# Expert-loop staging: combine-weight product split from its transpose, a separate slot for gathered tokens, and a later gate-row setup

A Trainium2 kernel in Tile, reviewed for correctness before it was run.

## The reference

~~~python
import math
import jax, jax.numpy as jnp
from jax import lax
import numpy as np
D_MODEL = 1024
BATCH = 1
SEQ = 256
DEPTH = 1
GRID_W = 64
CTX_LEN = 256
D_MIX = D_MODEL
D_FOURIER = D_MIX // 4
FOURIER_GROUPS = 4
D_FG = D_FOURIER // FOURIER_GROUPS
HEAD_DIM = 64
NA_HEADS = (D_MIX // 2) // HEAD_DIM
D_NA = NA_HEADS * HEAD_DIM
D_CONV = D_MIX - D_FOURIER - D_NA
CONV_WIDTH = 3
D_IN_PROJ = D_FOURIER + 3 * D_NA + 3 * D_CONV
NA_KH = 8
NA_KW = 16
NA_QB = 16
NA_KB = 32
N_GROUPS = 4
EXPERTS_PER_GROUP = 8
N_EXPERTS = N_GROUPS * EXPERTS_PER_GROUP
TOP_K = 2
D_EXPERT = 512
EPS = 1e-6
NEG_INF = -1e30
kernel_name = "hybrid_fourier_natten_shortconv_hmoe_dit"
def rms_norm(x, gain):
    xf = x.astype(jnp.float32)
    y = xf * lax.rsqrt(jnp.mean(xf * xf, axis=-1, keepdims=True) + EPS)
    return (y * gain.astype(jnp.float32)).astype(x.dtype)
def split_in(u):
    o = [D_FOURIER, D_FOURIER + D_NA, D_FOURIER + 2 * D_NA, D_FOURIER + 3 * D_NA,
         D_FOURIER + 3 * D_NA + D_CONV, D_FOURIER + 3 * D_NA + 2 * D_CONV]
    f, q, k, v, gb, gc, h = jnp.split(u, o, axis=-1)
    heads = lambda t: t.reshape(*t.shape[:-1], NA_HEADS, HEAD_DIM)
    return f, heads(q), heads(k), heads(v), gb, gc, h
def fourier_mix(f):
    b, n, _ = f.shape
    fg = f.reshape(b, n, FOURIER_GROUPS, D_FG).astype(jnp.float32)
    out = jnp.fft.fft2(fg, axes=(1, 3), norm="ortho").real
    return out.reshape(b, n, D_FOURIER).astype(f.dtype)
def short_conv(h, w):
    return lax.conv_general_dilated(
        h, w[:, None, :].astype(h.dtype), window_strides=(1,), padding=((1, 1),),
        dimension_numbers=("NWC", "WIO", "NWC"), feature_group_count=h.shape[-1])
def na_latent(q, k, v, kc, vc, rpb):
    b, n, h, dh = q.shape
    rows = n // GRID_W
    kh = min(NA_KH, rows)
    ncb = GRID_W // NA_QB
    r = jnp.arange(rows)
    row_start = jnp.clip(r - kh // 2, 0, rows - kh)
    row_idx = row_start[:, None] + jnp.arange(kh)[None, :]
    cols = jnp.arange(GRID_W)
    col_start = jnp.clip(cols - NA_KW // 2, 0, GRID_W - NA_KW)
    band_start = jnp.clip(col_start[::NA_QB], 0, GRID_W - NA_KB)
    band_idx = band_start[:, None] + jnp.arange(NA_KB)[None, :]
    qcol = cols.reshape(ncb, NA_QB)
    qcs = col_start.reshape(ncb, NA_QB)
    kcol = band_idx[:, None, :]
    valid = (kcol >= qcs[..., None]) & (kcol < qcs[..., None] + NA_KW)
    roff = row_idx - r[:, None] + (NA_KH - 1)
    coff = jnp.clip(kcol - qcol[..., None] + (NA_KW - 1), 0, 2 * NA_KW - 2)
    bias = rpb[:, roff[:, None, None, :, None], coff[None, :, :, None, :]]
    qg = q.reshape(b, rows, ncb, NA_QB, h, dh)
    kg = k.reshape(b, rows, GRID_W, h, dh)
    vg = v.reshape(b, rows, GRID_W, h, dh)
    ri = row_idx[:, :, None, None]
    ci = band_idx[None, None]
    kb = kg[:, ri, ci]
    vb = vg[:, ri, ci]
    s_loc = jnp.einsum("brcqhd,brkcjhd->bhrcqkj", qg, kb).astype(jnp.float32)
    s_loc = jnp.where(valid[:, :, None, :], s_loc + bias.astype(jnp.float32), NEG_INF)
    s_ctx = jnp.einsum("brcqhd,blhd->bhrcql", qg, kc).astype(jnp.float32)
    kj = kh * NA_KB
    s = jnp.concatenate([s_loc.reshape(*s_loc.shape[:5], kj), s_ctx], axis=-1)
    p = jax.nn.softmax(s, axis=-1).astype(v.dtype)
    p_loc = p[..., :kj].reshape(s_loc.shape)
    p_ctx = p[..., kj:]
    o = (jnp.einsum("bhrcqkj,brkcjhd->brcqhd", p_loc, vb)
         + jnp.einsum("bhrcql,blhd->brcqhd", p_ctx, vc))
    return o.reshape(b, n, h * dh)
def na_context(qc, kc, vc):
    s = jnp.einsum("blhd,bmhd->bhlm", qc, kc).astype(jnp.float32)
    p = jax.nn.softmax(s, axis=-1).astype(vc.dtype)
    o = jnp.einsum("bhlm,bmhd->blhd", p, vc)
    return o.reshape(*o.shape[:2], D_NA)
def mix_out(f, attn, conv, w_fourier, w_out):
    return jnp.concatenate([fourier_mix(f) @ w_fourier, attn, conv], axis=-1) @ w_out
def hier_moe(t, w_rg, b_rg, w_re, b_re, w_gate, w_up, w_down):
    n_tok = t.shape[0]
    g_logits = (t @ w_rg + b_rg).astype(jnp.float32)
    g_prob = jax.nn.softmax(g_logits, axis=-1)
    g_idx = jnp.argmax(g_logits, axis=-1)
    g_w = jnp.take_along_axis(g_prob, g_idx[:, None], axis=-1)
    e_logits = (t @ w_re + b_re).astype(jnp.float32).reshape(n_tok, N_GROUPS, EXPERTS_PER_GROUP)
    e_sel = jnp.take_along_axis(e_logits, g_idx[:, None, None], axis=1)[:, 0]
    top_v, top_i = lax.top_k(e_sel, TOP_K)
    pair_w = g_w * jax.nn.softmax(top_v, axis=-1)
    expert_id = g_idx[:, None] * EXPERTS_PER_GROUP + top_i
    combine = jnp.sum(jax.nn.one_hot(expert_id, N_EXPERTS, dtype=jnp.float32)
                      * pair_w[..., None], axis=1).astype(t.dtype)
    y = jnp.zeros_like(t)
    for e in range(N_EXPERTS):
        he = jax.nn.silu(t @ w_gate[e]) * (t @ w_up[e])
        y = y + combine[:, e:e + 1] * (he @ w_down[e])
    return y
def trunk_layer(x, xc, mod_x, mod_c, norm1, norm2, w_in, w_fourier, w_conv, rpb, w_out,
                w_rg, b_rg, w_re, b_re, w_gate, w_up, w_down, last):
    b, n, d = x.shape
    l = xc.shape[1]
    sh1, sc1, g1, sh2, sc2, g2 = jnp.split(mod_x[:, None, :], 6, axis=-1)
    csh1, csc1, cg1, csh2, csc2, cg2 = jnp.split(mod_c, 6, axis=-1)
    scale = 1.0 / math.sqrt(HEAD_DIM)
    ux = (rms_norm(x, norm1) * (1 + sc1) + sh1) @ w_in
    uc = (rms_norm(xc, norm1) * (1 + csc1) + csh1) @ w_in
    fx, qx, kx, vx, bx, cx, hx = split_in(ux)
    fc, qc, kc, vc, bc, cc, hc = split_in(uc)
    attn_x = na_latent(qx * scale, kx, vx, kc, vc, rpb)
    conv_x = bx * short_conv(cx * hx, w_conv)
    x = x + g1 * mix_out(fx, attn_x, conv_x, w_fourier, w_out)
    if not last:
        attn_c = na_context(qc * scale, kc, vc)
        conv_c = bc * short_conv(cc * hc, w_conv)
        xc = xc + cg1 * mix_out(fc, attn_c, conv_c, w_fourier, w_out)
    hx2 = rms_norm(x, norm2) * (1 + sc2) + sh2
    if last:
        y = hier_moe(hx2.reshape(-1, d), w_rg, b_rg, w_re, b_re, w_gate, w_up, w_down)
        x = x + g2 * y.reshape(b, n, d)
    else:
        hc2 = rms_norm(xc, norm2) * (1 + csc2) + csh2
        tok = jnp.concatenate([hx2.reshape(-1, d), hc2.reshape(-1, d)], axis=0)
        y = hier_moe(tok, w_rg, b_rg, w_re, b_re, w_gate, w_up, w_down)
        x = x + g2 * y[:b * n].reshape(b, n, d)
        xc = xc + cg2 * y[b * n:].reshape(b, l, d)
    return x, xc
def setup_inputs(seed: int = 0) -> dict:
    key = jax.random.key(seed)
    ks = jax.random.split(key, 24)
    d = D_MODEL
    nrm = lambda k, shape, s: jax.random.normal(k, shape, jnp.float32) * s
    return {
        "x": nrm(ks[0], (BATCH, SEQ, d), 1.0),
        "c": nrm(ks[1], (BATCH, d), 1.0),
        "ctx": nrm(ks[2], (BATCH, CTX_LEN, d), 1.0),
        "c_ctx": nrm(ks[3], (d,), 1.0),
        "w_ada": nrm(ks[4], (DEPTH, d, 6 * d), 0.5 * d ** -0.5),
        "b_ada": nrm(ks[5], (DEPTH, 6 * d), 0.02),
        "norm1": 1.0 + nrm(ks[6], (DEPTH, d), 0.05),
        "norm2": 1.0 + nrm(ks[7], (DEPTH, d), 0.05),
        "w_in": nrm(ks[8], (DEPTH, d, D_IN_PROJ), d ** -0.5),
        "w_fourier": nrm(ks[9], (DEPTH, D_FOURIER, D_FOURIER), D_FOURIER ** -0.5),
        "w_conv": nrm(ks[10], (DEPTH, CONV_WIDTH, D_CONV), CONV_WIDTH ** -0.5),
        "rpb": nrm(ks[11], (DEPTH, NA_HEADS, 2 * NA_KH - 1, 2 * NA_KW - 1), 0.1),
        "w_out": nrm(ks[12], (DEPTH, D_MIX, d), D_MIX ** -0.5),
        "w_rg": nrm(ks[13], (DEPTH, d, N_GROUPS), d ** -0.5),
        "b_rg": nrm(ks[14], (DEPTH, N_GROUPS), 0.01),
        "w_re": nrm(ks[15], (DEPTH, d, N_EXPERTS), d ** -0.5),
        "b_re": nrm(ks[16], (DEPTH, N_EXPERTS), 0.01),
        "w_gate": nrm(ks[17], (DEPTH, N_EXPERTS, d, D_EXPERT), d ** -0.5),
        "w_up": nrm(ks[18], (DEPTH, N_EXPERTS, d, D_EXPERT), d ** -0.5),
        "w_down": nrm(ks[19], (DEPTH, N_EXPERTS, D_EXPERT, d), D_EXPERT ** -0.5),
        "norm_final": 1.0 + nrm(ks[20], (d,), 0.05),
    }
def reference(x, c, ctx, c_ctx, w_ada, b_ada, norm1, norm2, w_in, w_fourier, w_conv, rpb,
              w_out, w_rg, b_rg, w_re, b_re, w_gate, w_up, w_down, norm_final):
    xc = ctx
    sc = jax.nn.silu(c)
    scc = jax.nn.silu(c_ctx)
    for li in range(DEPTH):
        mod_x = sc @ w_ada[li] + b_ada[li]
        mod_c = scc @ w_ada[li] + b_ada[li]
        x, xc = trunk_layer(x, xc, mod_x, mod_c, norm1[li], norm2[li], w_in[li], w_fourier[li],
                            w_conv[li], rpb[li], w_out[li], w_rg[li], b_rg[li], w_re[li],
                            b_re[li], w_gate[li], w_up[li], w_down[li], li == DEPTH - 1)
    return rms_norm(x, norm_final)
_drawn_inputs = setup_inputs
def setup_inputs(seed=0):
    import zlib
    import numpy as np
    out = dict(_drawn_inputs(seed))
    spreads = {}
    factors = {'norm2': 2.891, 'rpb': 8.0, 'b_rg': 8.0, 'b_re': 5.854}
    for name, (base, spread) in spreads.items():
        noise = np.random.default_rng([zlib.crc32(name.encode()), seed]).standard_normal(out[name].shape)
        drawn = base * np.exp(spread * noise) if base else spread * noise
        out[name] = __import__('jax').numpy.asarray(drawn.astype(out[name].dtype))
    for name, factor in factors.items():
        out[name] = (out[name] * factor).astype(out[name].dtype)
    return out
~~~

## The kernel before

This version passed the check below.

Parts that the change does not touch are left out, as marked.

~~~python
import math
from contextlib import ExitStack
from functools import partial
from itertools import product
import numpy as np
import concourse.bass as bass
import concourse.tile as tile
from concourse import mybir
from concourse.masks import make_identity
from concourse._compat import with_exitstack
F32 = mybir.dt.float32
F32R = mybir.dt.float32r
BF16 = mybir.dt.bfloat16
I32 = mybir.dt.int32
U32 = mybir.dt.uint32
AF = mybir.ActivationFunctionType
OP = mybir.AluOpType
AX = mybir.AxisListType
PSUM = bass.MemoryType.PSUM
P = 128
D = 1024
SEQ = 256
NJ = D // P
HEADS = 8
DH = 64
GW = 64
ROWS = SEQ // GW
KW = 16
NG, EPG = 4, 8
NE = NG * EPG
DE = 512
CAP = 32
EPS = 1e-6
NEG = -1e30
OFF = 1000.0
PIECES = ((0, 0, 256), (1, 0, 256), (2, 0, 256), (3, 0, 128), (3, 128, 256))
NSLAB = 10
MIX = (0, 1, 6, 7, 2, 3, 4, 5)
ORDER = (0, 1, 4, 2, 3, 5, 6, 7)
CA = {}
# ... lines 41 to 45 left out
CA_W = _n
CB = {}
# ... lines 48 to 51 left out
CB_W = _n
STEPS = """
# ... lines 54 to 67 left out
def tile_kernel(ctx: ExitStack, tc: tile.TileContext, x, cx, small_a, small_b, b_g1, b_g2, w_ada, w_in, w_out, w_gu, w_dn, out):
    nc = tc.nc
    PE, DVE, ACT, POOL, SP = nc.tensor, nc.vector, nc.scalar, nc.gpsimd, nc.sync
    ctx.enter_context(tc.manual_schedule())
    keep = ctx.enter_context(tc.tile_pool(name="keep", bufs=1, side="left"))
    slabs = ctx.enter_context(tc.tile_pool(name="slabs", bufs=1, side="left"))
    pro = ctx.enter_context(ExitStack())
    pp = pro.enter_context(tc.tile_pool(name="pre", bufs=1, side="right"))
    ps = pro.enter_context(tc.tile_pool(name="ps", bufs=1, space=PSUM))
    def blk(i, n=P):
        return slice(i * n, (i + 1) * n)
    live = set()
    more = []
    def take(name, dt=F32):
        if more and more[-1] is None:
            more[-1] = name
            return more[0].tile([P, 4096], dt, name=name, tag="slab", bufs=1)
        assert len(live) < NSLAB, sorted(live)
        live.add(name)
        return slabs.tile([P, 4096], dt, name=name, tag="slab", bufs=NSLAB)
    def hold(name, dt=F32):
        t = take(name, dt)
        POOL.tensor_copy(t[:, 0:1], zero)
        return t
    queue = []
    for c in range(4):
# ... lines 94 to 102 left out
    def pump():
        while queue:
# ... lines 105 to 107 left out
            if not (kind in ("ctx", "g2") or name in live):
                if NSLAB == len(live) and (not more or more[-1]):
                    return
                loaded[kind, i] = take(name)
            queue.pop()
# ... lines 113 to 119 left out
            elif kind == "g2":
                SP.dma_start(rg[0:P:32, :], src)
            elif kind == "dn" and i == NE - 1:
                v = [w.rearrange("p (q k f) -> p q k f", q=4, k=4) for w in (loaded[kind, i], src)]
# ... lines 124 to 137 left out
    xs = keep.tile([P, 2, D], F32, name="xs")
    sa = keep.tile([P, CA_W], F32, name="sa")
    rg = sa[:, 0:256]
    SP.dma_start(sa, small_a)
    for t in range(2):
# ... lines 143 to 162 left out
    acc = pp.tile([P, 2048], F32, name="acc")
    pump()
    ident = keep.tile([P, P], F32, name="ident")
    make_identity(nc, ident)
    ones = keep.tile([P, P], F32, name="ones")
    DVE.memset(ones, 1.0)
    onesb = keep.tile([P, P], BF16, name="onesb")
    DVE.memset(onesb, 1.0)
    cst = keep.tile([P, 8], F32, name="cst")
# ... lines 172 to 177 left out
    iota_e = keep.tile([P, NE], F32, name="iota_e")
    POOL.iota(iota_e, pattern=[[1, NE]], base=0, channel_multiplier=0, allow_small_or_imprecise_dtypes=True)
    iota_r = keep.tile([P, CAP], F32, name="iota_r")
    POOL.tensor_scalar(iota_r, iota_e[:, 0:CAP], -OFF, None, op0=OP.add)
    trib = keep.tile([P, P], BF16, name="trib")
# ... lines 183 to 186 left out
    def normalise(src):
        for s in range(2):
            st = pp.tile([P, 2], F32, name="st", bufs=2)
# ... lines 190 to 192 left out
    def transposed():
        for s in range(2):
            for h in range(2):
                pt = ps.tile([P, 4, P], F32, name="b", tag="b", bufs=8)
                for j in range(4):
                    PE.transpose(pt[:, j, :], xnb[s][:, blk(4 * h + j)], ident)
                (ACT.copy if h else DVE.tensor_copy)(ut[:, 4 * h:4 * h + 4, s * P:(s + 1) * P], pt)
    ACT.activation(sct[:, :, 0], sa[:, CA["c"]], AF.Silu)
    ACT.activation(sct[:, :, 1], sa[:, CA["cc"]], AF.Silu)
    scx = keep.tile([P, NJ], F32, name="scx")
    DVE.tensor_copy(scx, sct[:, :, 0])
    step = {}
    def at(name):
        def put(f):
            step[name] = f
            return f
        return put
    def each(form, *ranges):
        def put(f):
            for k in product(*ranges):
                step[form.format(*k)] = partial(f, *k)
            return f
        return put
    held = {}
    def bank(shape=(P, 512), key=None):
        b = ps.tile(list(shape), F32, name="b", tag="b", bufs=8)
        if key is not None:
            held[key] = b
        return b
    g8 = slab_a[0:96, 3328:3392].bitcast(BF16)
    rpb3 = slab_a[0:96, 3392:3420].bitcast(BF16)
# ... lines 224 to 240 left out
    def _(g):
        pb = bank((64, 8, 64), ("band", g))
        for i in range(8):
            ck = 8 * g + i
            PE.matmul(pb[:, i, 0:56], g8[:, 63 - ck:127 - ck], rpb3, start=True, stop=True)
    def banded(rl, g):
        src = held["band", g][:, :, 0:56].rearrange("p c (h r) -> p h r c", r=7)
# ... lines 248 to 265 left out
    def _(c):
        ACT.copy(rq[c % 2], held["ar", c][:, 0:128])
    def columns(key, r, n):
        pt = bank((P, n // P, P), key)
        for cb in range(n // P):
            PE.transpose(pt[:, cb, :], r[:, cb * P:(cb + 1) * P], ident)
    def column(key):
        return held[key].rearrange("p c (q r) -> p r q c", q=4)
    @each("fc{}", range(4))
    def _(c):
# ... lines 276 to 282 left out
    def tokens(s):
        return slice(s * SEQ, (s + 1) * SEQ)
    @each("U{}{}", range(2), range(4))
    def _(s, c):
# ... lines 287 to 293 left out
    def _(s, c):
        for j in (2 * c, 2 * c + 1):
            ACT.copy(uhl[0][:, j, tokens(s)], ut[:, j, tokens(s)])
    @each("L{}{}", range(2), range(4))
    def _(s, c):
# ... lines 299 to 322 left out
    def _(k):
        ACT.copy(ut[:, 4:8, SEQ + k * P:SEQ + (k + 1) * P], held["ctx", k, 1])
    def piece(kind, t, j, h, a):
        k = 2 if kind == "ada1" else 4
# ... lines 327 to 340 left out
    def sum_rows(key, a, bias=False):
        pa = bank((P, 256), key)
        for q in range(4):
            if bias:
                r = slice(32 * (q // 2), 32 * (q // 2) + 1)
                PE.matmul(pa[blk(q, 32), :], ones[r, 0:32], bq[r, blk(q % 2, 256)], start=True, stop=False)
            PE.matmul(pa[blk(q, 32), :], ones[:, 0:32], a[:, blk(q, 256)], start=not bias, stop=True)
    def area():
        f = loaded["small", 0]
        return {"dft": f[:, CB["dft"]].rearrange("p (t f) -> p t f", t=2), "bd": f[:, CB["bd"]].rearrange("p (s f) -> p s f", s=2),
                "wf": f[:, CB["wf"]].rearrange("p (m f) -> p m f", m=2), "w12": f[:, 1280:2304].rearrange("p (s m f) -> p s m f", s=2, m=2),
                "at": f[:, 512:1024].rearrange("p (m f) -> p m f", m=2), "vo": f[:, 1024:1280].rearrange("p (m f) -> p m f", m=2),
                "rg1": f[:, 2048:2304], "acc2": f[:, 2304:3328], "r2": f[:, 3328:3584], "yf": f[:, 3584:4096].rearrange("p (m f) -> p m f", m=2),
                "pt2": [f[:, blk(i, 1024)].rearrange("p (k n) -> p k n", k=4) for i in range(2)]}
    sh2 = keep.tile([P, 1, NJ], F32, name="sh2")
    a2 = keep.tile([P, 1, NJ], F32, name="a2")
    g1b, junk = acc[:, 0:D], acc[:, D:2 * D]
    wr = sa[:, CA["wr"]].rearrange("p (j f) -> p j f", j=NJ)
    lb = keep.tile([P, 40], F32, name="lb")
    step["ss1"] = lambda: sum_rows("ss1", acc[:, 0:D], True)
    step["rs1"] = lambda: ACT.copy(area()["rg1"], held["ss1"])
    step["ssh"] = lambda: sum_rows("ssh", acc[:, D:2 * D])
    step["rsh"] = lambda: ACT.copy(r1, held["ssh"])
    step["cs"] = lambda: columns("cs", r1, 256)
    step["csa"] = lambda: DVE.tensor_tensor(sh2.rearrange("p o (q c) -> p (o q) c", q=4), column("cs")[:, 0, :, :],
                                            sa[:, CA["b2"]][:, 0:8].rearrange("p (q c) -> p q c", q=4), OP.add)
    step["ss2"] = lambda: sum_rows("ss2", area()["acc2"])
    step["rs2"] = lambda: ACT.copy(area()["r2"], held["ss2"])
    step["co2"] = lambda: columns("co2", area()["r2"], 256)
    @at("c2a")
# ... lines 371 to 380 left out
    step["lba"] = lambda: DVE.tensor_tensor(sa[0:1, CA["br"]], sa[0:1, CA["br"]], held["lb"][0:1, :], OP.add)
    step["lc"] = lambda: PE.matmul(bank((P, 40), "lc"), ones[0:1, :], sa[0:1, CA["br"]], start=True, stop=True)
    step["lcd"] = lambda: DVE.tensor_copy(lb, held["lc"])
    @at("g3")
    def _():
# ... lines 386 to 391 left out
        pump()
    step["g3a"] = lambda: DVE.tensor_tensor(rg, held["g3"], rg, OP.add)
    step["ss3"] = lambda: sum_rows("ss3", area()["acc2"])
    step["g4"] = lambda: DVE.tensor_tensor(rg, held["ss3"], rg, OP.add)
    @each("sp{}", range(4))
    def _(q):
        PE.matmul(bank((P, 256), ("sp", q)), ones[32 * q:32 * q + 1, :], area()["rg1"][32 * q:32 * q + 1, :], start=True, stop=True)
    @each("sq1{}", range(4))
    def _(q):
        ACT.copy(g1b[:, blk(q, 256)], held["sp", q])
    TERMS = ((0, 0), (0, 1), (1, 0))
    chunks = [("in", i, c) for c in range(4) for i in (0, 1)] + [("in", i, c) for i in (3, 2, 4) for c in range(4)] + [("out", n // 4, n % 4) for n in ORDER]
    split, done = {}, set()
    @each("hi{}", range(28))
    def _(n):
        kind, i, c = chunks[n]
        ws = split[n] = pp.tile([P, 2, 1024], F32R, name="ws", tag="ws", bufs=3)
        ACT.copy(ws[:, 0], loaded[kind, i][:, blk(c, 1024)])
    @each("lo{}", range(28))
    def _(n):
# ... lines 412 to 435 left out
    XT, CT, ALL = slice(0, SEQ), slice(SEQ, 2 * SEQ), slice(0, 512)
    @each("fg{}", range(4))
    def _(c):
        if c == 0:
            bank((P, 2, SEQ), "pf"), bank((P, 2, SEQ), "pg")
        project(0, c, [[(held["pf"][:, t, :], XT, blk(t), False) for t in range(2)], [(held["pg"][:, m, :], blk(2 + m), XT, True) for m in range(2)]])
    def keys(c):
        project(1, c, [[(held["pk", m], blk(m), ALL, True)] for m in range(4)])
    def keys0(which):
        if which == 0:
            for m in range(4):
                bank((P, 512), ("pk", m))
        project(1, 0, [[(held["pk", m][:, s], blk(m), s, True) for s in (XT, CT)] for m in range(4)], which)
    each("k{}", range(1, 4))(keys)
    step["kx0"], step["k0"] = partial(keys0, 0), partial(keys0, 1)
    step["ft"] = lambda: DVE.tensor_copy(ft, held["pf"])
    step["gb"] = lambda: ACT.copy(gbt, held["pg"])
    @at("kv")
    def _():
# ... lines 455 to 459 left out
    def _(m):
        ACT.copy(held["kt"][:, m, :], held["pk", m])
    @each("v{}", range(4))
    def _(c):
# ... lines 464 to 468 left out
    def _(t):
        ACT.copy(held["vt"][:, t, :], held["pv", t])
    def pairs(i, key, c):
        if c == 0:
            for k in range(2):
                bank((P, 2, SEQ), (key, k))
        project(i, c, [[(held[key, k][:, m, :], blk(2 * k + m), XT, True) for m in range(2)] for k in range(2)])
    each("q{}", range(4))(partial(pairs, 2, "pq"))
    each("c{}", range(4))(partial(pairs, 4, "pc"))
    step["qt0"] = lambda: ACT.copy(qt[:, 0:2, :], held["pq", 0])
    step["qt1"] = lambda: DVE.tensor_copy(qt[:, 2:4, :], held["pq", 1])
    def mixed(high, j, src):
        cat = held["cat"]
        if high:
            ACT.copy(cat[:, 0, j, :], src)
        else:
            DVE.tensor_tensor(cat[:, 1, j, :], src, cat[:, 0, j, :].bitcast(F32), OP.subtract)
    @each("ch{}", range(2))
    def _(s):
        pj = bank((P, 2, 256), ("ch", s))
        for m in range(2):
            PE.matmul(pj[:, m, :], area()["bd"][:, s, :], area()["wf"][:, m, :], start=True, stop=True)
    @each("w1{}", range(2))
    def _(s):
        ACT.copy(area()["w12"][:, s], held["ch", s])
    @each("po{}", range(2))
    def _(m):
# ... lines 496 to 499 left out
    def _(m):
        ACT.copy(area()["at"][:, m, :], held["po", m])
    ev, od = slice(0, 129), slice(129, 256)
    @each("fo{}", range(2))
# ... lines 504 to 508 left out
    def _(o):
        ACT.copy(area()["vo"][:, o, 0:127], held["fo", o][:, od])
        ACT.copy(area()["yf"][:, o, ev], held["fo", o][:, ev])
    @each("fz{}", range(2))
    def _(o):
        y, v, pj = area()["yf"][:, o, :], area()["vo"][:, o, 0:127], held["fo", o]
        DVE.tensor_tensor(y[:, od], pj[:, 127:0:-1], v[:, ::-1], OP.subtract)
        DVE.tensor_tensor(y[:, 1:128], pj[:, 1:128], v, OP.add)
    each("mf{}", range(2))(lambda o: mixed(True, o, area()["yf"][:, o, :]))
    each("ml{}", range(2))(lambda o: mixed(False, o, area()["yf"][:, o, :]))
    wc = sa[:, CA["conv"]]
    step["cv0"] = lambda: ACT.copy(ct, held["pc", 0])
    @at("cv1")
    def _():
# ... lines 523 to 525 left out
    def _(m):
# ... lines 527 to 530 left out
        DVE.tensor_tensor(z, z, gbt[:, m, :], OP.mult)
    each("cm{}", range(2))(lambda m: mixed(True, 6 + m, ct[:, m, :]))
    each("cl{}", range(2))(lambda m: mixed(False, 6 + m, ct[:, m, :]))
    pb = [[acc[:, blk(2 * i + hh, 512)] for hh in range(2)] for i in range(2)]
    mxs = pp.tile([P, 8, 4], F32, name="mx")
    @each("s{}", range(8))
    def _(u):
        m, t = divmod(u, 2)
        for hh in range(2):
            o = DH * hh
            PE.matmul(bank(key=("s", u, hh)), qt[o:o + DH, m, blk(t)], held["kt"][o:o + DH, m, :], start=True, stop=True)
    @each("X{}", range(8))
    def _(u):
# ... lines 544 to 570 left out
    each("y{}_", range(8))(lambda u: DVE.tensor_copy(area()["pt2"][0][:, :, blk(u % 2)], held["t", u, 0]))
    each("z{}_", range(8))(lambda u: ACT.copy(area()["pt2"][1][:, :, blk(u % 2)], held["t", u, 1]))
    @each("p{}", range(4))
    def _(m):
        po = bank((P, SEQ), ("p", m))
        for k in range(4):
            for hh in range(2):
                PE.matmul(po[blk(hh, DH), :], held["vt"][:, k, blk(2 * m + hh, DH)], area()["pt2"][hh][:, k, :], start=(k == 0), stop=(k == 3))
    each("ph{}", range(4))(lambda m: mixed(True, 2 + m, held["p", m]))
    each("pl{}", range(4))(lambda m: mixed(False, 2 + m, held["p", m]))
    @each("m{}t{}{}", range(NJ), range(2), range(2))
# ... lines 582 to 595 left out
    lg = keep.tile([P, 2, 8 + NE], F32, name="lg")
    gl, le = lg[:, :, 0:8], lg[:, :, 8:]
    ss = keep.tile([P, 4], F32, name="ss")
    mg = keep.tile([P, 2, 8], F32, name="mg")
    ig = keep.tile([P, 2, 8], U32, name="ig")
    sm = keep.tile([P, 2, 16], F32, name="sm")
    ng = keep.tile([P, 2, NG], F32, name="ng")
    me = keep.tile([P, 2, 8], F32, name="me")
    ie = keep.tile([P, 2, 8], U32, name="ie")
    oh = keep.tile([P, 2, 2, NE], F32, name="oh")
    msk = keep.tile([P, 2, NE], BF16, name="msk")
    cmb = keep.tile([P, 2, NE], F32, name="cmb")
    rk = keep.tile([P, 2, NE], F32, name="rk")
# ... lines 609 to 618 left out
            PE.transpose(pt[:, j, :], xs[:, t, blk(4 * h + j)], ident)
    @each("sx{}{}", range(2), range(2))
    def _(t, h):
        ACT.activation(junk[:, blk(h, 512)], xs[:, t, blk(h, 512)], AF.Square, accum_out=ss[:, 2 * t + h:2 * t + h + 1])
    @each("cx{}{}", range(2), range(2))
    def _(t, h):
        if "x1t" not in held:
            held["x1t"] = pp.tile([P, NJ, SEQ], F32, name="x1t", tag="ws", bufs=3)
        DVE.tensor_copy(held["x1t"][:, 4 * h:4 * h + 4, blk(t)], held["tx", t, h])
    @each("lg{}{}", range(2), range(2))
    def _(t, h):
        if ("pl", t) not in held:
            bank((P, 40), ("pl", t))
            held["n", t] = 0
        for j in range(4 * h, 4 * h + 4):
            PE.matmul(held["pl", t], held["x1t"][:, j, blk(t)], wr[:, j, :], start=held["n", t] == 0, stop=held["n", t] == NJ - 1)
            held["n", t] += 1
    @each("rr{}", range(2))
    def _(t):
        DVE.tensor_tensor(rr[:, t:t + 1], ss[:, 2 * t:2 * t + 1], ss[:, 2 * t + 1:2 * t + 2], OP.add)
        inv_rms(rr[:, t:t + 1], rr[:, t:t + 1])
    def route(t):
        lv = le[:, t, :].rearrange("p (g e) -> p g e", g=NG)
        return [lambda: DVE.scalar_tensor_tensor(lg[:, t, :], held["pl", t], rr[:, t:t + 1], lb, op0=OP.mult, op1=OP.add),
                lambda: DVE.max(mg[:, t, :], gl[:, t, :]),
                lambda: DVE.max_index(ig[:, t, :], mg[:, t, :], gl[:, t, :]),
                lambda: DVE.tensor_tensor(ng[:, t, :], iota_e[:, 0:NG], ig[:, t, 0:1].to_broadcast([P, NG]), OP.not_equal),
                lambda: DVE.scalar_tensor_tensor(lv, ng[:, t, :, None].to_broadcast([P, NG, EPG]), NEG, lv, op0=OP.mult, op1=OP.add),
                lambda: DVE.max(me[:, t, :], le[:, t, :]),
                lambda: DVE.max_index(ie[:, t, :], me[:, t, :], le[:, t, :]),
                lambda: DVE.tensor_tensor(oh[:, t], iota_e[:, None, :].to_broadcast([P, 2, NE]), ie[:, t, 0:2, None].to_broadcast([P, 2, NE]), OP.is_equal),
                lambda: DVE.tensor_tensor(msk[:, t, :], oh[:, t, 0, :], oh[:, t, 1, :], OP.add)]
    def run(names):
        for name in names.split():
            step[name]()
    run("g8 b0 b1 Ba0 B0 Ba1")
    normalise(xs)
    run("B1")
    transposed()
    run(STEPS)
    def onehot(g, st, *ts):
        for t in ts or (slice(0, 2),):
            r = rk[:, t, 4 * g:4 * g + 4]
            n = list(st[:, t].shape)
            DVE.tensor_tensor(st[:, t], r[..., None].to_broadcast(n), iota_r[:, None, :].to_broadcast(n) if len(n) == 3 else
                              iota_r[:, None, None, :].to_broadcast(n), OP.is_equal)
        return st
    fsr = keep.tile([P, 2, 4, CAP], F32, name="fsr")
    def place(t, p):
        return [lambda: DVE.scalar_tensor_tensor(rk[:, t, :], msk[:, t, :], -OFF, p, op0=OP.mult, op1=OP.add),
                lambda: onehot(0, fsr, t),
                lambda: DVE.tensor_scalar(fsr[:, t], fsr[:, t], rr[:, t:t + 1], None, op0=OP.mult)]
    routes = route(0), route(1)
    for fs in routes:
        fs.pop(0)()
    pro.close()
    over = keep.tile([P, 1], I32, name="over")
    ge = keep.tile([P, 2, NG], F32, name="ge")
    more += [ctx.enter_context(tc.tile_pool(name="more", bufs=1, side="right")), None]
    pump()
    mo = ctx.enter_context(tc.tile_pool(name="mo", bufs=1, side="right", reuse_waits="tile"))
    pm = ctx.enter_context(tc.tile_pool(name="pm", bufs=1, space=PSUM))
    def mbank(shape=(P, 512), tag="b"):
        return pm.tile(list(shape), F32, name="m", tag=tag, bufs={"b": 7, "f": 1}[tag])
    py = {}
    for a, b in ((0, 512), (512, 768), (768, 1024)):
        whole = mbank((P, 2, 256)) if a else None
        for t in range(2):
            py[t, a, b] = whole[:, t, :] if a else mbank()
            PE.matmul(py[t, a, b], ident, xs[:, t, a:b], start=(t == 0 or not a), stop=False)
    pr = mbank((P, 3, NE))
    for fs in zip(*routes):
        for f in fs:
            f()
    PE.matmul(pr[:, 0, :], trib, msk[:, 0, :], start=True, stop=True)
    for i, first_ in ((1, trib), (2, onesb)):
        PE.matmul(pr[:, i, :], onesb, msk[:, 0, :], start=True, stop=False)
        PE.matmul(pr[:, i, :], first_, msk[:, 1, :], start=False, stop=True)
    for fs in zip(place(0, pr[:, 0, :]), place(1, pr[:, 1, :])):
        for f in fs:
            f()
    DVE.tensor_reduce(most, pr[:, 2, :], axis=AX.X, op=OP.max)
    g2q = mo.tile([P, 256], F32, name="g2q")
    pq = mbank((P, 256))
    for q in range(4):
        PE.matmul(pq[blk(q, 32), :], ones[32 * q:32 * q + 1, 0:32], rg[32 * q:32 * q + 1, :], start=True, stop=True)
    ACT.copy(g2q, pq)
    def weights():
        DVE.tensor_scalar(over, most, float(CAP), None, op0=OP.is_gt)
        for t in range(2):
            DVE.tensor_scalar(sm[:, t, 1:2], mg[:, t, 0:1], -1.0, None, op0=OP.mult)
            ACT.activation(ge[:, t, :], gl[:, t, 0:4], AF.Exp, bias=sm[:, t, 1:2], scale=1.0, accum_out=sm[:, t, 2:3])
        DVE.tensor_tensor(sm[:, :, 6:7], me[:, :, 1:2], me[:, :, 0:1], OP.subtract)
        ACT.activation(sm[:, :, 7:8], sm[:, :, 6:7], AF.Exp)
        DVE.tensor_scalar(sm[:, :, 8:9], sm[:, :, 7:8], 1.0, None, op0=OP.add)
        DVE.tensor_tensor(sm[:, :, 8:9], sm[:, :, 8:9], sm[:, :, 2:3], OP.mult)
        DVE.reciprocal(sm[:, :, 10:11], sm[:, :, 8:9])
        DVE.tensor_tensor(sm[:, :, 11:12], sm[:, :, 10:11], sm[:, :, 7:8], OP.mult)
        DVE.tensor_tensor(oh, oh, sm[:, :, 10:12, None].to_broadcast([P, 2, 2, NE]), OP.mult)
        DVE.tensor_tensor(cmb, oh[:, :, 0, :], oh[:, :, 1, :], OP.add)
    state = {}
    def group(g):
        st = fst if g == 0 else onehot(g, mo.tile([P, 2, 4, CAP], F32, name="st"))
        if g:
            DVE.tensor_tensor(fsr, st, rr[:, :, None, None].to_broadcast([P, 2, 4, CAP]), OP.mult)
        state[g] = [st, None, None]
    def weighted(g):
        sw = mo.tile([P, 2, 4, CAP], F32, name="sw", tag="sw")
        POOL.tensor_tensor(sw, state[g][0], cmb[:, :, 4 * g:4 * g + 4, None].to_broadcast([P, 2, 4, CAP]), OP.mult)
        pg = mbank((P, 2, P))
        for t in range(2):
            PE.transpose(pg[:, t, :], sw[:, t], ident)
        state[g][1] = mo.tile([P, 2, P], F32, name="sl", tag="sl")
        ACT.copy(state[g][1], pg)
    def gathered(e):
        pg = mbank((P, 256))
        for t in range(2):
            for q in range(4):
                PE.matmul(pg[32 * q:32 * q + 32, :], fsr[:, t, e % 4, :], xs[:, t, blk(q, 256)], start=(t == 0), stop=(t == 1))
        gt = mo.tile([P, 256], F32, name="gt", tag="sw")
        (DVE.tensor_copy if e == 0 else ACT.copy)(gt, pg)
        return gt
    def placed(e, gt):
        pt = mbank((P, 2, 4, CAP))
        for c in range(2):
            PE.transpose(pt[:, c], gt[:, blk(c)], ident)
        dst = xg[:, e % 4].rearrange("p (q c) n -> p c q n", c=2)
        for v, op, src in ((a2, OP.mult, pt), (sh2, OP.add, dst)):
            w = v.rearrange("p o (q c) -> p (o c) q", c=2)[..., None].to_broadcast([P, 2, 4, CAP])
            DVE.tensor_tensor(dst, src, w, op)
    def scatter(g):
        _, sl, yg = state[g]
        for (t, a, b), p in py.items():
            PE.matmul(p, sl[:, t, :], yg[:, a:b], start=False, stop=False)
    def hidden(e, between={}):
        wgu = [loaded[f"gu{h}", e].rearrange("p (s j f) -> p s j f", s=2, j=4) for h in range(2)]
        pg = mbank((P, 2, P))
        for j in range(NJ):
            for q in range(4):
                PE.matmul(pg[32 * q:32 * q + 32], xg[:, e % 4, j, :], wgu[j // 4][:, :, j % 4, q * P:(q + 1) * P],
                          start=(j == 0), stop=(j == NJ - 1))
            if j % 4 == 3:
                drop(f"gu{j // 4}_{e}")
                pump()
            for f in between.get(j, ()):
                f()
        sg = mo.tile([P, P], F32, name="sg", tag="sg", bufs=2)
        ACT.activation(sg, pg[:, 0, :], AF.Silu)
        hh = mo.tile([P, P], F32, name="hh", bufs=2)
        DVE.tensor_tensor(hh, pg[:, 1, :], sg, OP.mult)
        for f in between.get(NJ, ()):
            f()
        pt = mbank((P, P))
        PE.transpose(pt, hh, ident)
        ht = mo.tile([P, P], F32, name="ht", bufs=2)
        DVE.tensor_copy(ht, pt)
        for f in between.get(NJ + 1, ()):
            f()
        return ht
    def project_down(e, ht, yg, i):
        wdn = loaded["dn", e].rearrange("p (q k f) -> p q k f", q=4, k=4)
        pd = mbank((P, 256))
        for k in range(4):
            for q in range(4):
                PE.matmul(pd[32 * q:32 * q + 32, :], ht[:, 32 * k:32 * k + 32], wdn[:, q, k, :], start=(k == 0), stop=(k == 3))
        drop(f"dn_{e}")
        pump()
        for q in range(4):
            rows = blk(q, 32)
            DVE.tensor_tensor(yg[blk(i, 32), blk(q, 256)], pd[rows, :], g2q[rows, :], OP.mult)
    def upto(e):
        got = {}
        def fetch():
            got["gt"] = gathered(e + 1)
        def put():
            placed(e + 1, got["gt"])
        if e in (15, NE - 1):
            return hidden(e)
        if e == 0:
            return hidden(e, {NJ: [fetch], NJ + 1: [put]})
        fetch()
        return hidden(e, {2: [put]})
    def expert(e):
        g, i = divmod(e, 4)
        ht = upto(e)
        if i == 0:
            if g not in (0, 4):
                scatter(g - 1)
            state[g][2] = mo.tile([P, D], F32, name="yg", tag="yg")
        project_down(e, ht, state[g][2], i)
        if i == 1:
            if g == 0:
                weights()
            weighted(g)
        if i == 2 and g < NE // 4 - 1:
            group(g + 1)
    def gain_rows():
        for h in range(2):
            pb = mbank((P, 4, P))
            for j in range(4):
                PE.matmul(pb[:, j, :], sa[:, CA["nf"]][:, 4 * h + j:4 * h + j + 1].to_broadcast([P, P]), ident, start=True, stop=True)
            ACT.copy(nfb[:, blk(h, 512)], pb)
    def gate_rows():
        for q in range(4):
            pb = mbank((P, 256))
            PE.matmul(pb, ones[32 * q:32 * q + 1, :], rg[32 * q:32 * q + 1, :], start=True, stop=True)
            ACT.copy(g2b[:, blk(q, 256)], pb)
    def overflow():
        late = mo.tile([P, 2, NE], F32, name="late")
        DVE.scalar_tensor_tensor(late, rk, CAP - OFF - 0.5, cmb, op0=OP.is_gt, op1=OP.mult)
        for t in range(2):
            xt = mo.tile([P, D], F32, name="xt", tag="yg")
            DVE.tensor_scalar(xt, xs[:, t, :], rr[:, t:t + 1], None, op0=OP.mult)
            xf = mo.tile([P, NJ, P], F32, name="xf", tag="xg")
            for j in range(NJ):
                pt = mbank((P, P), "f")
                PE.transpose(pt, xt[:, blk(j)], ident)
                DVE.tensor_scalar(xf[:, j, :], pt, a2[:, 0, j:j + 1], sh2[:, 0, j:j + 1], op0=OP.mult, op1=OP.add)
            for e in range(NE):
                gu = w_gu[e].rearrange("h p (s j f) -> p h s j f", s=2, j=4)
                dn = w_dn[e].rearrange("p (q k f) -> p q k f", q=4, k=4)
                for k in range(4):
                    pg = mbank((P, 2, P), "f")
                    for s in range(2):
                        w = mo.tile([P, NJ, P], F32, name="fw", tag="yg")
                        for h in range(2):
                            POOL.dma_start(w[:, 4 * h:4 * h + 4, :], gu[:, h, s, :, blk(k)])
                        for j in range(NJ):
                            PE.matmul(pg[:, s, :], w[:, j, :], xf[:, j, :], start=(j == 0), stop=(j == NJ - 1))
                    sg = mo.tile([P, P], F32, name="fs", tag="sg", bufs=2)
                    ACT.activation(sg, pg[:, 0, :], AF.Silu)
                    DVE.tensor_tensor(sg, pg[:, 1, :], sg, OP.mult)
                    for q in range(4):
                        wd = mo.tile([P, 256], F32, name="fd", tag="sw")
                        POOL.dma_start(wd, dn[:, q, k, :])
                        pd = mbank((P, 256), "f")
                        PE.matmul(pd, sg, wd, start=True, stop=True)
                        y = mo.tile([P, 256], F32, name="fy", tag="sl")
                        DVE.tensor_scalar(y, pd, late[:, t, e:e + 1], None, op0=OP.mult)
                        pd = mbank((P, 256), "f")
                        PE.matmul(pd, ones[32 * q:32 * q + 1, :], rg[32 * q:32 * q + 1, :], start=True, stop=True)
                        DVE.tensor_tensor(y, y, pd, OP.mult)
                        p = py[(t, 0, 512) if q < 2 else (t, 256 * q, 256 * q + 256)]
                        PE.matmul(p[:, blk(q, 256)] if q < 2 else p, ident, y, start=False, stop=False)
    def tokens():
        return mo.tile([P, 4, NJ, CAP], F32, name="xg", tag="xg")
    fst = mo.tile([P, 2, 4, CAP], F32, name="st")
    xg = tokens()
    group(0)
    placed(0, gathered(0))
    onehot(0, fst)
    for e in range(NE - 4):
        expert(e)
        if e == 15:
            scatter(3)
            n_over = nc.values_load(over[0:1, 0:1], min_val=0, max_val=1)
            with tc.If(n_over > 0):
                overflow()
            xg = tokens()
            placed(e + 1, gathered(e + 1))
    g = NE // 4 - 1
    expert(NE - 4)
    fin = take("fin")
    g2b, nfb = fin[:, 0:D], fin[:, D:2 * D]
    junk, sl1 = fin[:, 2 * D:2 * D + 512], fin[:, 2 * D + 512:2 * D + 768].rearrange("p (t n) -> p t n", t=2)
    gate_rows()
    expert(NE - 3)
    gain_rows()
    _, sl, yg = state[g]
    sw = mo.tile([P, 2, 4, CAP], F32, name="sw", tag="sw")
    for i in range(4):
        POOL.tensor_tensor(sw[:, :, i, :], state[g][0][:, :, 3, :], cmb[:, :, NE - 1:NE].to_broadcast([P, 2, CAP]), OP.mult)
    pg = mbank((P, 2, P))
    for t in range(2):
        PE.transpose(pg[:, t, :], sw[:, t], ident)
    ACT.copy(sl1, pg)
    expert(NE - 2)
    e = NE - 1
    fs = mo.tile([P, 8, 2], F32, name="fst")
    n = 3 * CAP
    def group_add(k):
        (t, a, b), p = list(py.items())[k]
        PE.matmul(p, sl[0:n, t, :], yg[0:n, a:b], start=False, stop=False)
    ht = hidden(e, {3: [partial(group_add, k) for k in (0, 1, 2)], 6: [partial(group_add, 3)], 7: [partial(group_add, k) for k in (4, 5)]})
    py = {(t, a): p for (t, a, b), p in py.items()}
    yg1 = mo.tile([P, D], F32, name="yg1", tag="yg")
    ACT.activation(fs[:, 7, :], zero.to_broadcast([P, 2]), AF.Sqrt)
    wdn = loaded["dn", e].rearrange("p (q k f) -> p q k f", q=4, k=4)
    def quarters(q, a, b):
        cs = slice(256 * q + a, 256 * q + b)
        pd = mbank((P, b - a))
        for k in range(4):
            PE.matmul(pd[blk(k, 32), :], ht[:, blk(k, 32)], wdn[:, q, k, a:b], start=True, stop=True)
        DVE.tensor_tensor(yg1[:, cs], pd, g2b[:, cs], OP.mult)
    def add(q, a, b):
        p0 = (0, 0, 512, 768)[q]
        cs = slice(256 * q + a, 256 * q + b)
        full = q > 0 and b == 256
        for t in range(2):
            PE.matmul(py[t, p0][:, cs.start - p0:cs.stop - p0], sl1[:, t, :], yg1[:, cs], start=False, stop=(full and (t == 1 or q < 2)))
    def squares(q):
        p0 = (0, 0, 512, 768)[q]
        cs = slice(p0, 256 * q + 256)
        for t in range(2):
            ACT.activation(junk[:, 0:cs.stop - p0], py[t, p0], AF.Square, accum_out=fs[:, q, t:t + 1])
    quarters(*PIECES[0])
    quarters(*PIECES[1])
    add(*PIECES[0])
    quarters(*PIECES[2])
    add(*PIECES[1])
    quarters(*PIECES[3])
    squares(1)
    add(*PIECES[2])
    quarters(*PIECES[4])
    squares(2)
    add(*PIECES[3])
    add(*PIECES[4])
    for t in range(2):
        DVE.tensor_tensor(xs[:, t, 0:512], py[t, 0], nfb[:, 0:512], OP.mult)
    DVE.tensor_tensor(fs[:, 4, :], fs[:, 1, :], fs[:, 2, :], OP.add)
    DVE.tensor_scalar(fs[:, 4, :], fs[:, 4, :], 1.0 / D, EPS, op0=OP.mult, op1=OP.add)
    squares(3)
    for t in range(2):
        ACT.activation(fs[:, 5, t:t + 1], fs[:, 3, t:t + 1], AF.Sqrt, bias=fs[:, 4, t:t + 1], scale=1.0 / D)
    DVE.reciprocal(fs[:, 6, :], fs[:, 5, :])
    drop(f"dn_{e}")
    a, b = 512, 768
    r = [fs[:, 6, t:t + 1] for t in range(2)]
    DVE.tensor_scalar(xs[:, 0, 0:a], xs[:, 0, 0:a], r[0], None, op0=OP.mult)
    SP.dma_start(out[blk(0), 0:a], xs[:, 0, 0:a])
    ACT.activation(xs[:, 1, 0:a], xs[:, 1, 0:a], AF.Copy, scale=r[1])
    ACT.dma_start(out[blk(1), 0:a], xs[:, 1, 0:a])
    for t in range(2):
# ... lines 952 to 954 left out
def _constants():
# ... lines 956 to 969 left out
    mask = np.tile(np.where(valid, 0.0, NEG), (2, 1))
# ... lines 971 to 974 left out
    f = np.float32
    return dft.astype(f), bd.reshape(P, 256).astype(f), mask.astype(f), g8.astype(f)
def _columns(v):
    return v.reshape(-1, P).T
def kernel(**inputs):
    import concourse.bacc as _bacc
# ... lines 981 to 1023 left out
    args = [nc.dram_tensor(f"in_{k}", v.shape, _mybir.dt.from_np(v.dtype), kind="ExternalInput").ap() for k, v in named.items()]
    args.append(nc.dram_tensor("out_y", (SEQ, D), F32, kind="ExternalOutput").ap())
    with _tile.TileContext(nc) as tc:
        tile_kernel(tc, *args)
    r = _run(nc, [{f"in_{k}": v for k, v in named.items()}], core_ids=[0])
    return r.results[0]["out_y"].reshape(1, SEQ, D)
~~~

## The change

The change takes setup work and engine waits off the critical path of the expert loop. The GPSIMD product of one-hot rows and combine weights is issued after a group's second expert, and its two PE transposes only after the third, so TensorE need not wait for GPSIMD. Gathered tokens get their own tag so that they no longer compete with the pending product for a slot, and `ht` drops to one buffer to pay for part of that space. The `g2q` gate rows are built after the first expert's tokens are gathered and placed, so the first expert can start sooner.

~~~diff
--- before.py
+++ after.py
@@ -697,13 +697,8 @@
     for fs in zip(place(0, pr[:, 0, :]), place(1, pr[:, 1, :])):
         for f in fs:
             f()
     DVE.tensor_reduce(most, pr[:, 2, :], axis=AX.X, op=OP.max)
-    g2q = mo.tile([P, 256], F32, name="g2q")
-    pq = mbank((P, 256))
-    for q in range(4):
-        PE.matmul(pq[blk(q, 32), :], ones[32 * q:32 * q + 1, 0:32], rg[32 * q:32 * q + 1, :], start=True, stop=True)
-    ACT.copy(g2q, pq)
     def weights():
         DVE.tensor_scalar(over, most, float(CAP), None, op0=OP.is_gt)
         for t in range(2):
             DVE.tensor_scalar(sm[:, t, 1:2], mg[:, t, 0:1], -1.0, None, op0=OP.mult)
@@ -724,8 +719,10 @@
         state[g] = [st, None, None]
     def weighted(g):
         sw = mo.tile([P, 2, 4, CAP], F32, name="sw", tag="sw")
         POOL.tensor_tensor(sw, state[g][0], cmb[:, :, 4 * g:4 * g + 4, None].to_broadcast([P, 2, 4, CAP]), OP.mult)
+        return sw
+    def turned(g, sw):
         pg = mbank((P, 2, P))
         for t in range(2):
             PE.transpose(pg[:, t, :], sw[:, t], ident)
         state[g][1] = mo.tile([P, 2, P], F32, name="sl", tag="sl")
@@ -734,9 +731,9 @@
         pg = mbank((P, 256))
         for t in range(2):
             for q in range(4):
                 PE.matmul(pg[32 * q:32 * q + 32, :], fsr[:, t, e % 4, :], xs[:, t, blk(q, 256)], start=(t == 0), stop=(t == 1))
-        gt = mo.tile([P, 256], F32, name="gt", tag="sw")
+        gt = mo.tile([P, 256], F32, name="gt", tag="gt")
         (DVE.tensor_copy if e == 0 else ACT.copy)(gt, pg)
         return gt
     def placed(e, gt):
         pt = mbank((P, 2, 4, CAP))
@@ -769,9 +766,9 @@
         for f in between.get(NJ, ()):
             f()
         pt = mbank((P, P))
         PE.transpose(pt, hh, ident)
-        ht = mo.tile([P, P], F32, name="ht", bufs=2)
+        ht = mo.tile([P, P], F32, name="ht")
         DVE.tensor_copy(ht, pt)
         for f in between.get(NJ + 1, ()):
             f()
         return ht
@@ -808,9 +805,11 @@
         project_down(e, ht, state[g][2], i)
         if i == 1:
             if g == 0:
                 weights()
-            weighted(g)
+            state[g][1] = weighted(g)
+        if i == 2:
+            turned(g, state[g][1])
         if i == 2 and g < NE // 4 - 1:
             group(g + 1)
     def gain_rows():
         for h in range(2):
@@ -865,8 +864,13 @@
     fst = mo.tile([P, 2, 4, CAP], F32, name="st")
     xg = tokens()
     group(0)
     placed(0, gathered(0))
+    g2q = mo.tile([P, 256], F32, name="g2q")
+    pq = mbank((P, 256))
+    for q in range(4):
+        PE.matmul(pq[blk(q, 32), :], ones[32 * q:32 * q + 1, 0:32], rg[32 * q:32 * q + 1, :], start=True, stop=True)
+    ACT.copy(g2q, pq)
     onehot(0, fst)
     for e in range(NE - 4):
         expert(e)
         if e == 15:
~~~

## The check

The check is the build for the chip, then a run in the instruction-level simulator with its race detector on. The run must end, and the outputs must be finite and agree with the reference within bounds. The ways it can end:

A. it passes
B. a data race: two accesses to the same memory (SBUF, PSUM or DRAM) that nothing orders, a PSUM bank conflict among them
C. a semaphore race: a wait that different increments can meet, or an increment or clear that is not ordered with a wait and can change what the wait sees
D. deadlock or hang: instructions wait on each other for ever, whether the build finds the cycle, the simulator stops, or the run times out
E. NaN or inf turns up in an output or on the way
F. wrong values: finite, but they differ from the reference by more than the check allows
G. a read of memory that was never written or still holds another tile's data, or an access out of bounds
H. the build refuses the kernel: no space, an operand or instruction that the hardware rules do not allow, or a check of the builder such as low-precision accumulation
I. the chip stops the program with an error

## The review, before the run

**`state[g][1]` and the `sw` slot (least trust).** This entry now has two meanings. After expert i=1 it holds the untransposed product, through `state[g][1] = weighted(g)`. After i=2 it holds `sl`, through `turned(g, state[g][1])`. Every reader must therefore come after i=2.

- `scatter(g - 1)` runs at i=0 of the next group, and `scatter(3)` runs after e=15. Both come after `turned`, so groups 0 to 6 are safe.
- The tail is different. With g=7, `expert(NE - 3)` is e=29, i=1, so `state[7][1]` is the product tile. Next come `gain_rows()` and `_, sl, yg = state[g]`. The name `sl` is bound to the raw product, while `turned(7, ...)` runs only inside `expert(NE - 2)`, e=30.

The tail then allocates another tile: `sw = mo.tile([P, 2, 4, CAP], F32, name="sw", tag="sw")`. Pool `mo` has `bufs=1`, so tag `sw` has a single slot. Its owner is group 7's product, which still has readers to come in program order:

- the two `PE.transpose(pg[:, t, :], sw[:, t], ident)` of `turned` in e=30;
- the six `group_add` matmuls in e=31, which read `sl[0:n, t, :]`, the same tile.

The new tile's first write is the GPSIMD `POOL.tensor_tensor(sw[:, :, i, :], ...)`. It must wait until the old tile is released, that is, after those PE instructions. PE reaches the tail's own transposes of the new `sw` before them, and those wait for the GPSIMD write. The schedule is manual, and the Trainium skill's TensorE page says matmuls start and complete in program order. The cycle is: GPSIMD write → old tile's release → later PE reads → earlier PE transposes → GPSIMD write. One slot and two overlapping lifetimes leave no way out.

In the old version `weighted(7)` finished its transposes in e=29, so the slot was free and `state[7][1]` was already `sl`. Even with a second slot, `group_add` would use the untransposed product as weights and give wrong sums.

**`gt` tag.** `gathered(e+1)` is written and `placed` reads it within the same expert. The next `gt` write follows those transposes on PE. The separate tag is needed, because a `gt` under `sw` between i=1 and i=2 would block in the same way. Safe.

**`ht` with one buffer.** `hidden(e)` writes it, and `project_down(e)` reads it on PE before `hidden(e+1)` produces the next one. Expert 31's `ht` is read only by `quarters`. Safe, at some cost in overlap.

**`sl` and `st`.** `turned(g)` at i=2 follows `scatter(g-1)` at i=0. `group(g+1)` replaces `st` after the GPSIMD product of i=1 has been issued, and tile tracking orders the two. Safe.

**Overflow branch.** `fd` under tag `sw` follows `turned(3)` at e=14. `fy` under tag `sl` follows `scatter(3)`. Safe.

**`g2q` move.** Its first use is `project_down(0)`, inside the loop and after the new position. `rg` was final at `g4`, and nothing between rewrites it. Safe.

**PSUM.** `py` holds four of the seven `b` banks, which leaves three to rotate. `pr`, `pg`, `pt` and `pq` are all evacuated promptly. Transposes that now come later do not hold a bank longer, since `pg` is allocated inside `turned`.

**Space.** `gt` adds 1024 bytes per partition and the lost `ht` buffer returns 512, so the net is +512. Eleven slabs take 176 KiB, `mo` about 15.8 KiB and `keep` roughly 16 KiB, against about 208 KiB usable by the Trainium skill's SBUF page. It is tight but probably fits; omitted declarations leave some doubt.

**Numerics and initialisation.** Apart from the tail, the operands and their order are unchanged.

Chances: A 2%, B 1%, C 1%, D 83%, E 1%, F 5%, G 3%, H 4%, I 0%.

Forecast: D

## The result

The version deadlocked.

~~~text
DeadlockException: Deadlock detected!
Tile sw_21469 (needed by I-21470, InstTensorTensor from kernel.py::894) is waiting for a slot of tag 'sw' (without tag= or offset=, a tile's tag is its name) of pool 'mo' (bufs=1); all of that tag's slots are held by sw_21455.
If the tiles on a line above must be live at the same time, raise bufs= for their tag or give some of them another tag.
  line 1030, in kernel: with _tile.TileContext(nc) as tc:
~~~

## The repair

A later version passed the same check. Against the failing version:

~~~diff
--- before.py
+++ after.py
@@ -721,18 +721,19 @@
         sw = mo.tile([P, 2, 4, CAP], F32, name="sw", tag="sw")
         POOL.tensor_tensor(sw, state[g][0], cmb[:, :, 4 * g:4 * g + 4, None].to_broadcast([P, 2, 4, CAP]), OP.mult)
         return sw
     def turned(g, sw):
         pg = mbank((P, 2, P))
         for t in range(2):
             PE.transpose(pg[:, t, :], sw[:, t], ident)
         state[g][1] = mo.tile([P, 2, P], F32, name="sl", tag="sl")
         ACT.copy(state[g][1], pg)
+        return pg
     def gathered(e):
         pg = mbank((P, 256))
         for t in range(2):
             for q in range(4):
                 PE.matmul(pg[32 * q:32 * q + 32, :], fsr[:, t, e % 4, :], xs[:, t, blk(q, 256)], start=(t == 0), stop=(t == 1))
         gt = mo.tile([P, 256], F32, name="gt", tag="gt")
         (DVE.tensor_copy if e == 0 else ACT.copy)(gt, pg)
         return gt
     def placed(e, gt):
@@ -802,19 +803,22 @@
             if g not in (0, 4):
                 scatter(g - 1)
             state[g][2] = mo.tile([P, D], F32, name="yg", tag="yg")
         project_down(e, ht, state[g][2], i)
         if i == 1:
             if g == 0:
                 weights()
             state[g][1] = weighted(g)
         if i == 2:
-            turned(g, state[g][1])
+            pg = turned(g, state[g][1])
+            if e > NE - 4:
+                for q in range(4):
+                    (ACT.copy if q % 2 else DVE.tensor_copy)(sl1[blk(q, 32)], pg[blk(3, 32)])
         if i == 2 and g < NE // 4 - 1:
             group(g + 1)
     def gain_rows():
         for h in range(2):
             pb = mbank((P, 4, P))
             for j in range(4):
                 PE.matmul(pb[:, j, :], sa[:, CA["nf"]][:, 4 * h + j:4 * h + j + 1].to_broadcast([P, P]), ident, start=True, stop=True)
             ACT.copy(nfb[:, blk(h, 512)], pb)
     def gate_rows():
@@ -882,27 +886,20 @@
             placed(e + 1, gathered(e + 1))
     g = NE // 4 - 1
     expert(NE - 4)
     fin = take("fin")
     g2b, nfb = fin[:, 0:D], fin[:, D:2 * D]
     junk, sl1 = fin[:, 2 * D:2 * D + 512], fin[:, 2 * D + 512:2 * D + 768].rearrange("p (t n) -> p t n", t=2)
     gate_rows()
     expert(NE - 3)
     gain_rows()
+    expert(NE - 2)
     _, sl, yg = state[g]
-    sw = mo.tile([P, 2, 4, CAP], F32, name="sw", tag="sw")
-    for i in range(4):
-        POOL.tensor_tensor(sw[:, :, i, :], state[g][0][:, :, 3, :], cmb[:, :, NE - 1:NE].to_broadcast([P, 2, CAP]), OP.mult)
-    pg = mbank((P, 2, P))
-    for t in range(2):
-        PE.transpose(pg[:, t, :], sw[:, t], ident)
-    ACT.copy(sl1, pg)
-    expert(NE - 2)
     e = NE - 1
     fs = mo.tile([P, 8, 2], F32, name="fst")
     n = 3 * CAP
     def group_add(k):
         (t, a, b), p = list(py.items())[k]
         PE.matmul(p, sl[0:n, t, :], yg[0:n, a:b], start=False, stop=False)
     ht = hidden(e, {3: [partial(group_add, k) for k in (0, 1, 2)], 6: [partial(group_add, 3)], 7: [partial(group_add, k) for k in (4, 5)]})
     py = {(t, a): p for (t, a, b), p in py.items()}
     yg1 = mo.tile([P, D], F32, name="yg1", tag="yg")
~~~

## Which parts matter

Each of these was run through the same check:

- only the part of the repair at lines 730 to 730 (from `def gathered(e):`) of the failing version: deadlocked, as before
- only the part of the repair at lines 891 to 899 (from `_, sl, yg = state[g]`) of the failing version: read memory that it had not written, or went out of bounds ("RuntimeError: Attempt to read data for sbuf tensor fin_21364 (id: 3162) accessed memory that's potentially conflicting with /   - gu1_28_21002 (line 87, id: 3131)")
- the repair without its part at lines 811 to 811 (from `turned(g, state[g][1])`) of the failing version: read memory that it had not written, or went out of bounds ("RuntimeError: Attempt to read data for sbuf tensor fin_21364 (id: 3162) accessed memory that's potentially conflicting with /   - gu1_28_21002 (line 87, id: 3131)")
- the repair without its part at lines 891 to 899 (from `_, sl, yg = state[g]`) of the failing version: deadlocked, as before

## Why

**The fault.** Pool `mo` has `bufs=1`, so tag `sw` has one slot. The change splits the old `weighted` in two. The GPSIMD product is now written at i == 1, and its two PE transposes move into `turned`, called at i == 2. Code between these two points that allocates another `sw` tile finds the slot occupied by a tile whose readers lie ahead of it. The tail of the last group is such a place.

In code order, with g = 7:
1. `expert(NE - 3)` is e = 29, i = 1. `state[g][1] = weighted(g)` writes group 7's product under tag `sw`. This is the holder, `sw_21455`: it is the last `sw` tile written before the tail's.
2. `_, sl, yg = state[g]` binds `sl` to that same product, since `turned` has not run.
3. The tail allocates its own `sw` tile, and `POOL.tensor_tensor(sw[:, :, i, :], ...)` is its first write. This is the waiter, `sw_21469`. The message gives line 894, and counting from `_, sl, yg = state[g]` at 891 reaches this instruction.
4. The tail's `PE.transpose(pg[:, t, :], sw[:, t], ident)` reads the waiter.
5. `expert(NE - 2)` is e = 30, i = 2, where `turned` reads the holder.
6. `group_add`, during e = 31, reads the holder again through `sl[0:n, t, :]`.

The waiter needs the holder's slot. The holder is free only after steps 5 and 6, which stand behind step 4 on PE. Step 4 needs the waiter's data, so the cycle closes.

Before the change, `weighted` made its transposes during e = 29. The slot was free again, and `state[g][1]` was already the transposed `sl`.

**The repair.** The part at 891 to 899 removes the deadlock. It deletes the tail's `sw` tile and its transposes, and puts `expert(NE - 2)` ahead of `_, sl, yg = state[g]`. Without this part the kernel still deadlocks. With it alone, the deadlock gives way to a read fault on `fin`.

That second fault follows from the deletion. `ACT.copy(sl1, pg)` was the only writer of `sl1`, a region of `fin`, and `add` reads `sl1`. The other regions of `fin` keep their writers. The repair without the part at 811 fails with the same message, so that part supplies the missing data. It copies `pg[blk(3, 32)]` into the four 32-row blocks of `sl1`.

These are the right values. Rows 96 to 127 of the group's transpose are the fourth expert's weights, and the deleted tail code computed those same weights four times over. The part at 730, `return pg`, only hands the bank to 811; alone it changes nothing.

This is a cure. The second `sw` tile is gone, and `sl` is now the transposed tile. Raising `bufs` for `sw`, as the message suggests, would leave `sl` bound to the untransposed product in `group_add`. Wrong sums would be expected (not run).

The new `gt` tag, the single `ht` buffer and the moved `g2q` block remain in the passing version. They are not the cause.

**Not settled.** The message names only the slot edge. The PE order that closes the cycle is read from the code and from `tc.manual_schedule()`, whose rules are not printed.

## On a chip

The build stops, so no program from this version reaches a chip. If the same order were hand-written with semaphores it would hang: the GPSIMD write would wait for PE reads queued behind transposes that wait for that write, and the Trainium skill's TensorE page ("TensorE: Matmul & The Clock Gate") states that matmuls start and complete in program order. This rests on that page and the code; nothing was run on a chip.

## The review in hindsight

The review was right in both letter and cause. The deciding step was to treat `state[g][1]` as a field with two meanings and list its readers. It found that the groups inside the loop read it after `turned`, while the tail reads it between i = 1 and i = 2. From there it counted one slot for tag `sw`, placed the tail's GPSIMD write ahead of the reads in e = 30 and e = 31, and closed the cycle through PE order. The tool's message names the same tag, pool and instruction.

It also saw that `sl` was bound to the untransposed product, which explains why the repair moves `expert(NE - 2)` ahead of that line. "Even with a second slot, `group_add` would use the untransposed product" remains untested.

One link was thinner than stated. The review supported the PE order with the manual schedule and a hardware rule about execution, but the build's order depends on what `tc.manual_schedule()` guarantees, which is not printed. The result is consistent with that reading.

## What to carry to other kernels

When a producer and its consumer are split so that the consumer runs a trip later, list every allocation of the same tag between the two points, including unrolled tail code outside the loop. With one slot, a new tile there waits for readers that come later in the code. If work that needs the new tile stands ahead of those readers on their in-order engine, the two wait on each other, and here the build reported the deadlock. Check too who reads a shared variable while it holds the intermediate value. When deleting the blocking code, find what else it wrote: here, removing it alone left `sl1` without a writer and turned the deadlock into a read fault.
